# A change to a kernel

A Trainium2 kernel in Tile for eight cores. Each change is traced through the code before it is run; then its result is given, and at the end why.

## The inputs

From the reference program:

~~~python
D_MODEL = 1024
BATCH = 1
SEQ = 512
DEPTH = 1
N_HEADS = 8
HEAD_DIM = 64
ATTN_WIDTH = N_HEADS * HEAD_DIM
MOBA_BLOCK = 256
MOBA_TOPK = 3
Q_BLOCK = 128
POOL_WINDOWS = (2, 4, 8, 16)
N_POOL_GROUPS = 4
POOL_WIDTH = D_MODEL // 2
POOL_GROUP = POOL_WIDTH // N_POOL_GROUPS
N_BUCKETS = 32
MAX_DISTANCE = 128
D_FF = 2816
CONV_WIDTH = 3
N_BRANCHES = 2
ALPHA = (2.0 * DEPTH) ** 0.25
BETA = (8.0 * DEPTH) ** -0.25
LN_EPS = 1e-5
IN_COLS = 3 * ATTN_WIDTH + POOL_WIDTH + N_BRANCHES * D_MODEL
NEG = -1e30
kernel_name = "hybrid_moba_pool_gated_deepnorm"
_drawn_inputs = setup_float32
def setup_float32(seed: int = 0) -> dict:
    key = jax.random.key(0)
    ks = jax.random.split(key, 20)
    f32 = jnp.float32
    nrm = lambda k, shape, s: jax.random.normal(k, shape, f32) * s
    x = jax.random.normal(ks[0], (BATCH, SEQ, D_MODEL), f32)
    w_in = nrm(ks[1], (DEPTH, D_MODEL, IN_COLS), D_MODEL ** -0.5)
    col_scale = jnp.ones((IN_COLS,), f32).at[2 * ATTN_WIDTH:3 * ATTN_WIDTH].set(BETA)
    w_in = w_in * col_scale
    rel_bias = nrm(ks[2], (N_HEADS, N_BUCKETS), 0.5)
    w_pool_group = nrm(ks[3], (DEPTH, N_POOL_GROUPS, POOL_GROUP, POOL_GROUP), POOL_GROUP ** -0.5)
    pool_scale = 1.0 + nrm(ks[4], (DEPTH, POOL_WIDTH), 0.02)
    w_branch_attn = nrm(ks[5], (DEPTH, ATTN_WIDTH, D_MODEL), ATTN_WIDTH ** -0.5 * BETA)
    w_branch_pool = nrm(ks[6], (DEPTH, POOL_WIDTH, D_MODEL), POOL_WIDTH ** -0.5 * BETA)
    w_out = nrm(ks[7], (DEPTH, D_MODEL, D_MODEL), D_MODEL ** -0.5 * BETA)
    ln1_g = 1.0 + nrm(ks[8], (DEPTH, D_MODEL), 0.02)
    ln1_b = nrm(ks[9], (DEPTH, D_MODEL), 0.02)
    w_ffn_in = nrm(ks[10], (DEPTH, D_MODEL, 2 * D_FF), D_MODEL ** -0.5)
    conv_w = nrm(ks[11], (DEPTH, CONV_WIDTH, D_FF), CONV_WIDTH ** -0.5)
    conv_b = nrm(ks[12], (DEPTH, D_FF), 0.01)
    w_ffn_out = nrm(ks[13], (DEPTH, D_FF, D_MODEL), D_FF ** -0.5 * BETA)
    ln2_g = 1.0 + nrm(ks[14], (DEPTH, D_MODEL), 0.02)
    ln2_b = nrm(ks[15], (DEPTH, D_MODEL), 0.02)
    return {"x": x, "w_in": w_in, "rel_bias": rel_bias, "w_pool_group": w_pool_group,
            "pool_scale": pool_scale, "w_branch_attn": w_branch_attn, "w_branch_pool": w_branch_pool,
            "w_out": w_out, "ln1_g": ln1_g, "ln1_b": ln1_b, "w_ffn_in": w_ffn_in,
            "conv_w": conv_w, "conv_b": conv_b, "w_ffn_out": w_ffn_out,
            "ln2_g": ln2_g, "ln2_b": ln2_b}
def setup_float32(seed=0):
    import zlib
    import numpy as np
    out = dict(_drawn_inputs(seed))
    spreads = {}
    factors = {'rel_bias': 8.0,
     'pool_scale': 25.232,
     'w_branch_attn': 3.195,
     'ln1_g': 2.857,
     'ln1_b': 2.706,
     'conv_b': 22.808,
     'ln2_g': 8.253,
     'ln2_b': 8.231}
    for name, (base, spread) in spreads.items():
        noise = np.random.default_rng([zlib.crc32(name.encode()), seed]).standard_normal(out[name].shape)
        drawn = base * np.exp(spread * noise) if base else spread * noise
        out[name] = __import__('jax').numpy.asarray(drawn.astype(out[name].dtype))
    for name, factor in factors.items():
        out[name] = (out[name] * factor).astype(out[name].dtype)
    return out
def setup_inputs():
    return {k: jnp.asarray(v).astype(jnp.bfloat16) for k, v in setup_float32(0).items()}
~~~

## The kernel

This version passes the check below.

~~~python
import math
import ml_dtypes
import numpy as np
import concourse.bass as bass
from concourse import mybir
from concourse.libnrt import PhysicalAddress, logical_to_physical_core_id
from concourse.replica_groups import get_dma_mask_from_physical
BF = mybir.dt.bfloat16
F32 = mybir.dt.float32
ACT = mybir.ActivationFunctionType
ALU = mybir.AluOpType
AX = mybir.AxisListType
bf16 = ml_dtypes.bfloat16
S, D, H, HD = 512, 1024, 8, 64
FF = 2816
FC = FF // 8
NB = FC // 16
ALPHA = 2.0 ** 0.25
EPS = 1e-5
NF = 639
RA = 1.0 / ALPHA
def input_shard_spec():
    chip = ("core_a", "core_b", "hbm")
    return {"rel_bias": (chip, None), "w_branch_attn": (None, None, chip),
            "w_out": (None, None, "hbm"), "w_ffn_out": (None, None, chip)}
def _bucket_table():
    n = np.arange(0, 512)
    nf = np.maximum(n, 1).astype(np.float32)
    large = 16 + (np.log(nf / np.float32(16)) / np.float32(math.log(8.0)) * np.float32(16)).astype(np.int32)
    large = np.minimum(large, 31)
    return np.where(n < 16, n, large)
def _consts():
    bk = _bucket_table()
    oh = np.zeros((33, NF), np.float32)
    for i in range(NF):
        d = 511 - i
        if d < 0:
            oh[32, i] = 1
        else:
            oh[bk[d], i] = 1
    band = np.zeros((8, 128, 304), np.float32)
    k = np.arange(128)[:, None]
    j = np.arange(144)[None, :]
    for c in range(8):
        w = (2, 4, 8, 16)[c // 2]
        m = ((j - k >= 0) & (j - k < w)).astype(np.float32)
        dg = (j == k).astype(np.float32)
        first = m / np.minimum(j + 1, w) - dg
        fhi = first.astype(bf16).astype(np.float32)
        band[c, :, 0:144] = m / w - dg
        band[c, :, 144:288] = fhi
        band[c, :, 288:304] = (first - fhi)[:, :16]
    return oh.astype(bf16), band.astype(bf16)
def kernel(tc, ins, outs):
    nc = tc.nc
    out = outs[0]
    oneh_np, band_np = _consts()
    c_oneh = nc.inline_tensor(oneh_np, name="c_oneh")
    c_band = nc.inline_tensor(band_np, name="c_band")
    x, w_in = ins["x"], ins["w_in"]
    PSUM = bass.MemoryType.PSUM
    with (
        nc.allow_non_contiguous_dma(reason="small loads"),
        tc.tile_pool(name="w", bufs=1) as wp,
        tc.tile_pool(name="ps", bufs=8, space=PSUM) as pp,
    ):
        ctr = [0]
        def T(shape, dt=BF, name=None):
            ctr[0] += 1
            nm = name or f"t{ctr[0]}"
            return wp.tile(list(shape), dt, name=nm, tag=nm)
        def PS(shape=(128, 512), dt=F32):
            ctr[0] += 1
            return pp.tile(list(shape), dt, name=f"ps{ctr[0]}", tag="ps")
        def after(load, ev):
            tc.add_manual_dep(load.ins, ev.ins.name,
                              mybir.DependencyInfo(mybir.DependencyClass.Sync, mybir.DependencyReason.DATA),
                              reason="keep the DMA queues free for the exchange")
        nt = (8, 8, 6)
        mm = nc.tensor.matmul
        pid = nc.sync.partition_id()
        pair, side = pid // 2, pid % 2
        vpid = nc.vector.partition_id()
        vpair = vpid // 2
        xs = [T([128, D], name=f"x{i}") for i in range(4)]
        eye_t = T([128, 128], name="eye")
        anti_t = T([128, 128], name="anti")
        oneh = T([33, NF], name="oneh")
        rb = T([33, 1], name="rb")
        frow = T([1, NF + 1], name="frow")
        hank = T([128, 512], name="hank")
        wq = T([128, 8, 4, 64], name="wq")
        wg = T([128, 2, 8, 128], name="wg")
        band = T([128, 304], name="band")
        xo = T([128, 2, 256], name="xo")
        wpg = T([128, 4, 128], name="wpg")
        psc4 = T([4, 128], name="psc4")
        wbp = T([128, 4, 128], name="wbp")
        wba = T([128, 4, 128], name="wba")
        wo = T([128, 8, 512], name="wo")
        lnt = [T([128, 2, (256, 128)[i]], name=f"lnt{i}") for i in range(2)]
        cw4 = T([4, FC], name="cw4")
        wfi = T([128, 2, 8, FC], name="wfi")
        wfo = T([128, NB, 128], name="wfo")
        r_a = [T([128, 4, 256], name=f"r_a{i}") for i in range(2)]
        r_p = [T([128, 4, 256], name=f"r_p{i}") for i in range(2)]
        r_m = [T([128, 8, 64], name=f"r_m{i}") for i in range(2)]
        r_hh = [T([128, 2, 8, 2, 64], name=f"r_h{i}") for i in range(2)]
        r_h = [r_hh[k // 2][:, k % 2, :, :, :] for k in range(4)]
        r_g = [[T([128, n, 256], name=f"r_g{a}{i}") for i, n in enumerate(nt)] for a in range(2)]
        r_st = [T([128, 8, n, 6], F32, name=f"r_st{i}") for i, n in enumerate((2, 2, 1, 1, 1, 1))]
        r_fin = [T([128, 8, 128], name=f"r_fin{i}") for i in range(4)]
        shared = [*r_a, *r_p, *r_m, *r_hh, *r_g[0], *r_g[1], *r_st, *r_fin]
        eye, anti = eye_t[:], anti_t[:]
        with (
            tc.collective(replica_groups=[list(range(8))], shared_outs=[t[:] for t in shared], sems=20) as cc,
            tc.manual_schedule(),
        ):
            s_ap, s_m = [[cc.sems[0]] * 2, [cc.sems[1]] * 2], cc.sems[2:4]
            s_st, s_fin, s_h = cc.sems[4:10], cc.sems[10:14], cc.sems[14:17]
            s_g = [[cc.sems[17]] * 3, [cc.sems[18], *[cc.sems[19]] * 2]]
            wt = T([128, 256], name="wt")
            nc.vector.memset(wt[:], 0.0)
            nc.vector.memset(eye, 0.0)
            nc.vector.memset(anti, 0.0)
            nc.gpsimd.affine_select(out=eye, in_=eye, compare_op=ALU.not_equal, fill=1.0, base=0, pattern=[[-1, 128]], channel_multiplier=1)
            nc.gpsimd.affine_select(out=anti, in_=anti, compare_op=ALU.not_equal, fill=1.0, base=-127, pattern=[[1, 128]], channel_multiplier=1)
            eps = T([128, 1], F32, name="eps")
            nc.gpsimd.memset(eps[:], EPS * RA * RA)
            nc.vector.memset(rb[:], -1e30)
            nc.vector.memset(frow[:, NF:], 0.0)
            pidx = T([1, 4], F32, name="pidx")
            nc.vector.memset(pidx[:, bass.ds(vpair, 1)], 0.0)
            nc.scalar.dma_start(out=xs[1][:], in_=x[0, 128:256, :])
            nc.scalar.dma_start(out=rb[0:32, :], in_=ins["rel_bias"][0, :].unsqueeze(1))
            nc.scalar.dma_start(out=oneh[:], in_=c_oneh[:, :])
            nc.scalar.preload_act_table(ACT.Exp)
            chain = []
            def paced(ld):
                chain.append(ld)
                if len(chain) > depth[0]:
                    after(ld, chain[-1 - depth[0]])
                return ld
            depth = [4]
            def ldx(i):
                nc.sync.dma_start(out=xs[i][:], in_=x[0, i * 128:(i + 1) * 128, :])
            def ldq(t):
                nc.sync.dma_start(
                    out=wq[:, :, t, :],
                    in_=w_in[0, :, bass.ds(pid * 64 + t * 512, 64)].rearrange("(c p) n -> p c n", p=128))
            def ldg(t):
                nc.sync.dma_start(
                    out=wg[:, t, :, :],
                    in_=w_in[0, :, bass.ds(pid * 128 + 2048 + t * 1024, 128)].rearrange("(c p) n -> p c n", p=128))
            def ldo(c):
                paced(nc.sync.dma_start(
                    out=wo[:, 2 * c:2 * c + 2, :],
                    in_=ins["w_out"][0, c * 256:(c + 1) * 256, :].rearrange("(c p) n -> p c n", p=128)))
            def ldi(c2, s):
                paced(nc.sync.dma_start(
                    out=wfi[:, s, c2 * 2:(c2 + 1) * 2, :],
                    in_=ins["w_ffn_in"][0, c2 * 256:(c2 + 1) * 256, bass.ds(pid * FC + s * FF, FC)].rearrange("(c p) n -> p c n", p=128)))
            def ldln(i):
                nme = ("ln1_g", "ln1_b", "ln2_g", "ln2_b")[i]
                if i < 2:
                    src = ins[nme][0, bass.ds(side * 512, 512)].rearrange("(q n) -> q n", q=2).unsqueeze(1).to_broadcast([2, 64, 256])
                else:
                    src = ins[nme][0, bass.ds(pid * 128, 128)].unsqueeze(0).to_broadcast([128, 128])
                nc.sync.dma_start(out=lnt[i // 2][:, i % 2, :], in_=src)
            wfo_r = ins["w_ffn_out"][0].rearrange("(R f) n -> R f n", R=8)
            def ldwfo(t):
                src = wfo_r[:, 128 * t:128 * t + 16 * nt[t], :].rearrange("R (a b) n -> R a b n", a=16)
                paced(nc.sync.dma_start(out=wfo[:, 8 * t:8 * t + nt[t], :], in_=src.rearrange("R a b n -> R a (b n)")))
            warm_ps = PS()
            def warm(n):
                for _ in range(n):
                    mm(warm_ps[:, 0:256], wt[:, 0:128], wt[:], start=True, stop=True)
            xT = [T([128, 8, 128], name=f"xT{i}") for i in range(4)]
            qT = T([128, S], name="qT")
            kT = T([128, S], name="kT")
            nc.gpsimd.memset(qT[64:128, :], 0.0)
            nc.gpsimd.memset(kT[64:128, :], 0.0)
            def xtr(i):
                for c0, c1, cp in ((0, 5, nc.vector.tensor_copy), (5, 8, nc.scalar.copy)):
                    ps = PS([128, c1 - c0, 128], BF)
                    for c in range(c0, c1):
                        nc.tensor.transpose(ps[:, c - c0, :], xs[i][:, c * 128:(c + 1) * 128], eye)
                    cp(xT[i][:, c0:c1, :], ps[:])
            def qk(i):
                sl = slice(i * 128, (i + 1) * 128)
                ps = PS([128, 128])
                for c in range(8):
                    mm(ps[:], wq[:, c, 0:2, :], xT[i][:, c, :], start=(c == 0), stop=(c == 7))
                nc.scalar.mul(qT[0:64, sl], ps[0:64, :], 0.125)
                nc.scalar.copy(kT[0:64, sl], ps[64:128, :])
            ldx(0)
            ldq(0)
            ldq(1)
            ldx(2)
            warm(11)
            xtr(0)
            xtr(1)
            ldx(3)
            ldq(2)
            ldq(3)
            for i, n, cp in ((0, 320, nc.vector.tensor_copy), (320, NF - 320, nc.scalar.copy)):
                ps = PS()
                mm(ps[0:1, 0:n], rb[:], oneh[:, i:i + n], start=True, stop=True)
                cp(frow[:, i:i + n], ps[0:1, 0:n])
            f1 = frow[:, 0:512]
            hv = [list(q) for q in f1.ap]
            nc.sync.dma_start(out=hank[:], in_=bass.AP(tensor=f1.tensor, offset=f1.offset, ap=[hv[0], [1, 128], [1, 512]]))
            ldg(0)
            nc.sync.dma_start(out=band[:], in_=c_band[bass.ds(pid, 1), :, :].rearrange("o p f -> (o p) f"))
            nc.sync.dma_start(out=psc4[:], in_=ins["pool_scale"][0, :].rearrange("(g d) -> g d", g=4))
            nc.sync.dma_start(out=cw4[0:3, :], in_=ins["conv_w"][0, :, bass.ds(pid * FC, FC)])
            ldg(1)
            nc.sync.dma_start(out=cw4[3:4, :], in_=ins["conv_b"][:, bass.ds(pid * FC, FC)])
            ldln(0)
            ldln(1)
            nc.sync.dma_start(out=wpg[:], in_=ins["w_pool_group"][0].rearrange("g c d -> (g c) d").rearrange("(p b) d -> p b d", b=4))
            nc.sync.dma_start(out=wbp[:], in_=ins["w_branch_pool"][0, :, bass.ds(pid * 128, 128)].rearrange("(g p) n -> p g n", p=128))
            nc.sync.dma_start(out=wba[:], in_=ins["w_branch_attn"][0].rearrange("(p b) n -> p b n", b=4))
            ev = {}
            sps, pt_ps, o_ps, d_ps, vp_ps, g_ps = {}, {}, {}, {}, {}, {}
            nm = T([128, 4], F32, name="nm")
            P = {i: T([128, 128 * (i + 1)], name=f"P{i}") for i in range(4)}
            den = T([128, 4], F32, name="den")
            rinv = T([128, 4], F32, name="rinv")
            diag = T([128, 4, 128], name="diag")
            PT = {i: T([128, i + 1, 128], name=f"PT{i}") for i in range(4)}
            vpn = [T([128, 2, 128], name=f"vpn{a}") for a in range(2)]
            v1 = [t[:, :, 0:64] for t in vpn]
            pn = [t[:, :, 64:128] for t in vpn]
            tg = {(br, a): T([128, 256], name=f"tg{br}{a}") for br in range(2) for a in range(2)}
            dT = [T([128, 256], name=f"dT{a}") for a in range(2)]
            aT = [T([64, 256], name=f"aT{a}") for a in range(2)]
            m0, m1 = ([T([128, 256], name=f"{nme}{a}") for a in range(2)] for nme in ("m0", "m1"))
            mx = [T([128, 8, 64], name=f"mx{a}") for a in range(2)]
            def twice(ap):
                return ap.rearrange("p (P s) -> p P s", P=4).unsqueeze(2).to_broadcast([ap.shape[0], 4, 2, 64])
            def vp(i):
                a = i // 2
                if a not in vp_ps:
                    vp_ps[a] = PS([128, 2, 128])
                for c in range(8):
                    mm(vp_ps[a][:, i % 2, :], xT[i][:, c, :], wq[:, c, 2:4, :], start=(c == 0), stop=(c == 7))
            def vp_out(a):
                (nc.vector.tensor_copy, nc.scalar.copy)[a](vpn[a][:], vp_ps[a][:])
            def score_qk(i):
                n = 128 * (i + 1)
                ps = sps[i] = PS()
                mm(ps[:, 0:n], qT[:, i * 128:(i + 1) * 128], kT[:, 0:n], start=True, stop=False)
            def score_bias(i):
                n = 128 * (i + 1)
                mm(sps[i][:, 0:n], anti, hank[:, 384 - 128 * i:512], start=False, stop=True)
            def score(i):
                score_qk(i)
                score_bias(i)
            def smax(i):
                smax_m(i)
                smax_e(i)
            def smax_m(i):
                n = 128 * (i + 1)
                nc.vector.tensor_reduce(nm[:, i:i + 1], sps[i][:, 0:n], axis=AX.X, op=ALU.max, negate=True)
            def smax_e(i):
                n = 128 * (i + 1)
                nc.scalar.activation(P[i][:], sps[i][:, 0:n], ACT.Exp, bias=nm[:, i:i + 1], accum_out=den[:, i:i + 1])
            def sdiag(i):
                nc.vector.reciprocal(rinv[:, i:i + 1], den[:, i:i + 1])
                nc.vector.tensor_scalar(diag[:, i, :], eye, rinv[:, i:i + 1], 0.5 * RA, op0=ALU.mult, op1=ALU.mult)
            def ptr(i):
                pt_ps[i] = [PS([128, min(4, i + 1), 128])] if i < 3 else [PS([128, 2, 128]), PS([128, 2, 128])]
                for k in range(i + 1):
                    ps = pt_ps[i][0][:, k, :] if i < 3 else pt_ps[i][k // 2][:, k % 2, :]
                    mm(ps, P[i][:, k * 128:(k + 1) * 128], diag[:, i, :], start=True, stop=True)
            def pv(i, ks):
                a = i // 2
                if a not in o_ps:
                    o_ps[a] = PS([128, 256])
                for k in ks:
                    mm(o_ps[a][0:64, (i % 2) * 128:(i % 2 + 1) * 128], v1[k // 2][:, k % 2, :], PT[i][:, k, :],
                       start=(k == 0), stop=(k == i), tile_position=(0, 0), skip_group_check=True)
            def gate(br, a, c0=0, c1=8):
                if c0 == 0:
                    g_ps[br, a] = PS([128, 256])
                for c in range(c0, c1):
                    for i in range(2):
                        mm(g_ps[br, a][:, i * 128:(i + 1) * 128], wg[:, br, c, :], xT[2 * a + i][:, c, :],
                           start=(c == 0 and i == 0), stop=(c == 7 and i == 1), skip_group_check=True)
                if c1 == 8:
                    nc.scalar.activation(tg[br, a][:], g_ps[br, a][:], ACT.Tanh, scale=0.5)
            def send_a(a):
                ev["a", a] = (nc.vector.tensor_copy, nc.scalar.copy)[a](aT[a][:], o_ps[a][0:64, :])
                cc.remote_dma_broadcast_einops(r_a[a][:], aT[a][:], remote_sem=s_ap[a][0],
                                               repeat="R (a b) s -> S (R a) b s", sizes=dict(b=4))
            def diff_pv(a):
                i = 2 * a + 1
                d_ps[a] = ps = PS([128, 256])
                def d(lw, rw, c0, **kw):
                    mm(ps[64:128, c0:c0 + rw.shape[1]], lw, rw, tile_position=(0, 64), skip_group_check=True, **kw)
                if a == 0:
                    d(pn[0][:, 0, :], band[:, 144:288], 0, start=True, stop=False)
                    pv(i, (0,))
                    d(pn[0][:, 0, :], band[:, 288:304], 0, start=False, stop=False)
                else:
                    d(pn[1][:, 0, :], band[:, 0:144], 0, start=True, stop=False)
                    pv(i, (0,))
                    d(pn[0][:, 1, :], band[:, 128:144], 0, start=False, stop=False)
                d(pn[a][:, 1, :], band[:, 0:128], 128, start=False, stop=True)
                pv(i, range(1, i + 1))
                ev["d", a] = nc.scalar.copy(dT[a][64:128, :], ps[64:128, :])
                cc.remote_dma_broadcast_einops(r_p[a][:], dT[a][64:128, :], remote_sem=s_ap[a][1],
                                               repeat="R (a b) s -> S (R a) b s", sizes=dict(b=4))
            def branch_pool(a):
                if a == 1:
                    cc.wait_inc(s_ap[1][0], 32, acquire=[r_p[1][:], r_a[1][:]])
                yp = PS([128, 256])
                for b in range(4):
                    mm(yp[:], wc[:, b, :], r_p[a][:, b, :], start=(b == 0), stop=(b == 3))
                nc.vector.scalar_tensor_tensor(m1[a][:], tg[1, a][:], 1.0, yp[:], op0=ALU.add, op1=ALU.mult)
            def branch_mm(a):
                ya = PS([128, 256])
                for b in range(4):
                    mm(ya[:], wba[:, b, :], r_a[a][:, b, :], start=(b == 0), stop=(b == 3))
                return ya
            def branch_att(a, ya):
                nc.vector.scalar_tensor_tensor(m0[a][:], tg[0, a][:], 1.0, ya[:], op0=ALU.add, op1=ALU.mult)
            def branch_mix(a):
                ev["m", a] = nc.vector.tensor_tensor(mx[a][:].rearrange("p (P d) s -> p P d s", d=2), twice(m0[a][:]), twice(m1[a][:]), op=ALU.add)
                cc.remote_dma_broadcast_einops(r_m[a][:], mx[a][:], remote_sem=s_m[a], rearrange="R p S s -> S p R s")
            qk(0)
            qk(1)
            xtr(2)
            score_qk(0)
            xtr(3)
            qk(2)
            score_qk(1)
            qk(3)
            vp(0)
            score_bias(1)
            smax(1)
            score_bias(0)
            smax(0)
            score(3)
            sdiag(1)
            sdiag(0)
            vp(1)
            vp_out(0)
            gate(0, 0, 0, 4)
            ptr(1)
            nc.vector.tensor_copy(PT[1][:], pt_ps[1][0][:])
            score(2)
            ptr(0)
            gate(0, 0, 4, 6)
            nc.vector.tensor_copy(PT[0][:], pt_ps[0][0][:])
            diff_pv(0)
            pv(0, (0,))
            send_a(0)
            ldo(0)
            after(chain[-1], ev["a", 0])
            ldln(2)
            ldo(1)
            ldln(3)
            for q in range(2):
                nc.sync.dma_start(out=xo[q * 64:(q + 1) * 64, :, :],
                                  in_=x[0].rearrange("(a t) n -> t a n", a=2)[bass.ds(pair * 64, 64), :, bass.ds(side * 512 + q * 256, 256)])
            ldo(2)
            ldo(3)
            smax_m(3)
            gate(0, 0, 6, 8)
            gate(1, 0, 0, 3)
            sc_ps = PS([128, 4, 4], BF)
            nc.tensor.transpose(sc_ps[:, 0, :], psc4[:], eye_t[0:4, 0:4])
            psc = T([128, 4], name="psc")
            nc.vector.tensor_copy(psc[:], sc_ps[:, 0, :])
            wt_ps = PS([128, 4, 128], BF)
            for b in range(4):
                nc.tensor.transpose(wt_ps[:, b, :], wpg[:, b, :], eye)
            wpT = T([128, 4, 128], name="wpT")
            nc.scalar.copy(wpT[:], wt_ps[:])
            smax_e(3)
            sw = T([128, 4, 128], name="sw")
            nc.vector.tensor_tensor(sw[:], wbp[:], psc[:].unsqueeze(2).to_broadcast([128, 4, 128]), op=ALU.mult)
            smax(2)
            gate(1, 0, 3, 8)
            vp(2)
            wc_ps = PS([128, 4, 128])
            for b in range(4):
                for g in range(4):
                    mm(wc_ps[32 * g:32 * g + 32, b, :], wpT[:, b, 32 * g:32 * g + 32], sw[:, g, :],
                       start=True, stop=True, tile_position=(0, 32 * g), skip_group_check=True)
            wc = T([128, 4, 128], name="wc")
            nc.vector.tensor_scalar(wc[:], wc_ps[:], 0.5 * RA, None, op0=ALU.mult)
            sdiag(3)
            sdiag(2)
            vp(3)
            vp_out(1)
            cc.wait_inc(s_ap[0][0], 32, acquire=[r_p[0][:], r_a[0][:]])
            ya = branch_mm(0)
            branch_att(0, ya)
            branch_pool(0)
            branch_mix(0)
            ptr(3)
            nc.scalar.copy(PT[3][:, 2:4, :], pt_ps[3][1][:])
            nc.scalar.copy(PT[3][:, 0:2, :], pt_ps[3][0][:])
            ptr(2)
            nc.vector.tensor_copy(PT[2][:], pt_ps[2][0][:])
            gate(0, 1)
            diff_pv(1)
            pv(2, range(3))
            send_a(1)
            gate(1, 1, 0, 4)
            def z_start(r, ws):
                z = PS([128, 256])
                for i, w in enumerate(ws):
                    mm(z[:], w, r, start=(i == 0), stop=False, skip_group_check=True)
                return z
            def z_add(z, lw, rw, last):
                for q in range(2):
                    mm(z[q * 64:(q + 1) * 64, :], lw, rw[:, q * 256:(q + 1) * 256],
                       start=False, stop=last, tile_position=(0, 64 * q), skip_group_check=True)
            class Norm:
                def __init__(self, z, ln, a):
                    self.z, self.ln, self.k = z, ln, 2 * ln + a
                    nme = f"l{ln}{a}"
                    self.m = T([128, 2], F32, name=nme + "m")
                    self.mu = self.m[:, 0:1]
                    self.st = T([128, 6], F32, name=nme + "st")
                    self.rs = T([128, 1], F32, name=nme + "rs")
                    self.t = T([128, 256], name=nme + "t")
                    self.o = T([128, 256], name=nme + "o")
                def stats(self):
                    ev["st", self.k] = nc.vector.bn_stats(self.st[:], self.z[:])
                def share(self):
                    r = r_st[self.k]
                    for dst, src in ((r[:, :, 0, :], self.st[:]), (r[64:128, :, 1, :], self.st[0:64, :]), (r[0:64, :, 1, :], self.st[64:128, :])):
                        cc.remote_dma_broadcast_einops(dst, src, remote_sem=s_st[self.k], repeat="R p s -> S p R s")
                def gather(self):
                    cc.wait_inc(s_st[self.k], 48, acquire=[r_st[self.k][:]])
                def mean(self):
                    r = r_st[self.k][:].rearrange("p (P h) w s -> p P (h w s)", h=2)[:, bass.ds(vpair, 1), :]
                    nc.vector.bn_aggr(self.m[:], r.rearrange("p o (g s) -> p (o g) s", s=6))
                    nc.scalar.activation(self.rs[:], self.m[:, 1:2], ACT.Abs_reciprocal_sqrt, bias=eps[:])
                def center(self):
                    nc.vector.scalar_tensor_tensor(self.t[:], self.z[:], self.mu, lnt[self.ln][:, 0, :], op0=ALU.subtract, op1=ALU.mult)
                def scale(self, i, n):
                    sl = slice(i * n, (i + 1) * n)
                    nc.vector.scalar_tensor_tensor(self.o[:, sl], self.t[:, sl], self.rs[:], lnt[self.ln][:, 1, sl], op0=ALU.mult, op1=ALU.add)
            class RowNorm:
                def __init__(self, zs, js, k):
                    self.zs, self.js, self.k, n = zs, js, k, len(js)
                    nme = f"r{k}"
                    self.m = T([128, n, 2], F32, name=nme + "m")
                    self.st = T([128, n, 6], F32, name=nme + "st")
                    self.rs = T([128, n], F32, name=nme + "rs")
                    self.t = T([128, n, 128], name=nme + "t")
                    for i, j in enumerate(js):
                        o2[j] = T([128, 128], name=f"o2{j}")
                def stats(self):
                    for i, z in enumerate(self.zs):
                        nc.vector.bn_stats(self.st[:, i, :], z)
                def share(self):
                    cc.remote_dma_broadcast_einops(r_st[self.k][:], self.st[:], remote_sem=s_st[self.k], repeat="R p n s -> S p R n s")
                def mean(self):
                    cc.wait_inc(s_st[self.k], 16, acquire=[r_st[self.k][:]])
                    for i in range(len(self.js)):
                        nc.vector.bn_aggr(self.m[:, i, :], r_st[self.k][:, :, i, :])
                    nc.scalar.activation(self.rs[:], self.m[:, :, 1], ACT.Abs_reciprocal_sqrt, bias=eps[:])
                def center(self):
                    for i, z in enumerate(self.zs):
                        nc.vector.scalar_tensor_tensor(self.t[:, i, :], z, self.m[:, i, 0:1], lnt[1][:, 0, :], op0=ALU.subtract, op1=ALU.mult)
                def scale(self):
                    for i, j in enumerate(self.js):
                        nc.vector.scalar_tensor_tensor(o2[j][:], self.t[:, i, :], self.rs[:, i:i + 1], lnt[1][:, 1, :], op0=ALU.mult, op1=ALU.add)
            o2 = {}
            hres = [T([128, 256], name=f"hres{a}") for a in range(2)]
            def residual(a):
                src = r_hh[a][:].rearrange("p i (P h) q s -> p i h q P s", h=2)
                src = src[:, bass.ds(vpid % 2, 1), bass.ds(vpid // 4, 1), bass.ds(vpid // 2 % 2, 1), :, :]
                nc.vector.tensor_copy(hres[a][:].rearrange("p (P s) -> p P s", P=4), src.rearrange("p i h q P s -> p (i h q P) s"))
            def z2_start(z, a, i):
                mm(z, hres[a][:, i * 128:(i + 1) * 128], eye, start=True, stop=False, skip_group_check=True)
            z1 = [z_start(xo[:, 0, :], [eye])]
            def project(a):
                cc.wait_inc(s_m[a], 16, acquire=[r_m[a][:]])
                for c in range(8):
                    z_add(z1[a], r_m[a][:, c, :], wo[:, c, :], c == 7)
            A = Norm(z1[0], 0, 0)
            def hsend(a, i):
                hps = PS([128, 128], BF)
                nc.tensor.transpose(hps[:], h1[a][:, i * 128:(i + 1) * 128], eye)
                hT = T([128, 2, 64], name=f"hT{a}{i}")
                ev["h", a, i] = (nc.scalar.copy, nc.vector.tensor_copy)[a](hT[:].rearrange("p q r -> p (q r)"), hps[:])
                k = a * 2 + i
                cc.remote_dma_broadcast_einops(r_h[k][:], hT[:], remote_sem=s_h[min(k, 2)], repeat="R p q s -> S p R q s")
            fps, cv, tail, ge, gT = {}, {}, {}, {}, {}
            def ffn_in(a, s, t, i):
                n = nt[t] * 16
                if (a, s, t) not in fps:
                    fps[a, s, t] = PS([128, 256])
                r = r_h[2 * a + i][:].rearrange("p (P h) q s -> p h q P s", h=2)
                for h in range(2):
                    for q in range(2):
                        mm(fps[a, s, t][0:n, :], wfi[:, s, 4 * h + 2 * q + i, 128 * t:128 * t + n], r[:, h, q, :, :],
                           start=(i == 0 and h == 0 and q == 0), stop=(i == 1 and h == 1 and q == 1))
            def conv(a, t):
                n = nt[t] * 16
                ps = fps[a, 0, t]
                c = cv[a, t] = T([128, 256], F32, name=f"cv{a}{t}")
                nc.scalar.activation(c[0:n, :], ps[0:n, :], ACT.Identity, bias=cw[0:n, t, 3:4], scale=cw[0:n, t, 2:3])
                if a == 0:
                    tail[t] = T([128, 2], F32, name=f"tail{t}")
                    nc.vector.tensor_copy(tail[t][0:n, :], ps[0:n, 254:256])
                def tap(k, d):
                    nc.vector.scalar_tensor_tensor(c[0:n, d:], ps[0:n, 0:256 - d], cw[0:n, t, k:k + 1], c[0:n, d:], op0=ALU.mult, op1=ALU.add)
                    if a == 1:
                        nc.vector.scalar_tensor_tensor(c[0:n, 0:d], tail[t][0:n, 2 - d:2], cw[0:n, t, k:k + 1], c[0:n, 0:d], op0=ALU.mult, op1=ALU.add)
                tap(1, 1)
                tap(0, 2)
            def gelu(a, t):
                n = nt[t] * 16
                ge[a, t] = T([128, 256], BF, name=f"ge{a}{t}")
                nc.scalar.activation(ge[a, t][0:n, :], cv[a, t][0:n, :], ACT.Gelu)
            def glu(a, t):
                n = nt[t] * 16
                g = gT[a, t] = T([n, 256], BF, name=f"gT{a}{t}")
                nc.vector.scalar_tensor_tensor(g[:], fps[a, 1, t][0:n, :], RA, ge[a, t][0:n, :], op0=ALU.mult, op1=ALU.mult)
                cc.remote_dma_broadcast_einops(r_g[a][t][:], g[:], remote_sem=s_g[a][t],
                                               repeat="R (a b) s -> S (R a) b s", sizes=dict(a=16))
            project(0)
            A.stats()
            A.share()
            gate(1, 1, 4, 8)
            gates = {(0, 0): ev["m", 0], (0, 1): ev["a", 1], (0, 3): ev["st", 0]}
            for s in range(2):
                for c2 in range(4):
                    if (s, c2) < (1, 2):
                        ldi(c2, s)
                        if (s, c2) in gates:
                            after(chain[-1], gates[s, c2])
            nc.scalar.preload_act_table(ACT.Abs_reciprocal_sqrt)
            nc.scalar.preload_act_table(ACT.Abs_reciprocal_sqrt)
            branch_pool(1)
            ya = branch_mm(1)
            A.gather()
            A.mean()
            branch_att(1, ya)
            A.center()
            z1.append(z_start(xo[:, 1, :], [eye]))
            B = Norm(z1[1], 0, 1)
            h1 = [A.o, B.o]
            cw_ps = PS([128, 3, 4], BF)
            cw = T([128, 3, 4], F32, name="cw")
            for t in range(3):
                nc.tensor.transpose(cw_ps[0:16 * nt[t], t, :], cw4[:, 128 * t:128 * t + 16 * nt[t]], eye_t[0:4, 0:4])
            branch_mix(1)
            warm(8)
            A.scale(0, 128)
            A.scale(1, 128)
            nc.vector.tensor_copy(cw[:, 0:2, :], cw_ps[:, 0:2, :])
            nc.vector.tensor_copy(cw[0:96, 2, :], cw_ps[0:96, 2, :])
            hsend(0, 0)
            hsend(0, 1)
            ldi(2, 1)
            after(chain[-1], ev["h", 0, 1])
            project(1)
            B.stats()
            for k in range(2):
                cc.wait_inc(s_h[k], 16, acquire=[r_h[k][:]])
            ffn_in(0, 0, 0, 0)
            B.share()
            ldi(3, 1)
            after(chain[-1], ev["st", 1])
            for t in range(3):
                ldwfo(t)
                after(chain[-1], ev["st", 1])
            ffn_in(0, 0, 1, 0)
            ffn_in(0, 0, 2, 0)
            ffn_in(0, 0, 0, 1)
            B.gather()
            B.mean()
            B.center()
            B.scale(0, 128)
            B.scale(1, 128)
            nc.scalar.preload_act_table(ACT.Gelu)
            ffn_in(0, 0, 1, 1)
            ffn_in(0, 0, 2, 1)
            hsend(1, 0)
            hsend(1, 1)
            ffn_in(0, 1, 0, 0)
            ffn_in(0, 1, 0, 1)
            cc.wait_inc(s_h[2], 32, acquire=[r_h[k][:] for k in range(2, 4)])
            for t in range(3):
                conv(0, t)
            gelu(0, 0)
            glu(0, 0)
            for t in range(1, 3):
                gelu(0, t)
                for i in range(2):
                    ffn_in(0, 1, t, i)
                glu(0, t)
            residual(0)
            for i in range(2):
                ffn_in(1, 0, 0, i)
            conv(1, 0)
            for i in range(2):
                ffn_in(1, 0, 1, i)
            conv(1, 1)
            gelu(1, 0)
            for i in range(2):
                ffn_in(1, 1, 0, i)
            glu(1, 0)
            for i in range(2):
                ffn_in(1, 0, 2, i)
            conv(1, 2)
            gelu(1, 1)
            for i in range(2):
                ffn_in(1, 1, 1, i)
            glu(1, 1)
            gelu(1, 2)
            nc.scalar.preload_act_table(ACT.Abs_reciprocal_sqrt)
            for i in range(2):
                ffn_in(1, 1, 2, i)
            glu(1, 2)
            residual(1)
            def ffn_out(z, a, i, t):
                if i == 0:
                    if a == 1 and t < 2:
                        cc.wait_inc(s_g[1][t], (16, 32)[t], acquire=[r[:] for r in (r_g[1][0:1], r_g[1][1:3])[t]])
                    elif t == 0:
                        cc.wait_inc(s_g[0][0], 48, acquire=[r[:] for r in r_g[0]])
                for b in range(nt[t]):
                    mm(z, r_g[a][t][:, b, i * 128:(i + 1) * 128], wfo[:, 8 * t + b, :],
                       start=False, stop=(t == 2 and b == nt[2] - 1), skip_group_check=True)
            def deliver(j):
                cc.remote_dma_broadcast_einops(r_fin[j][:], o2[j][:], remote_sem=s_fin[j], repeat="R p f -> S p R f")
                cc.wait_inc(s_fin[j], 16, acquire=[r_fin[j][:]])
                nc.sync.dma_start(out=out[0, 128 * j:128 * (j + 1), :], in_=r_fin[j][:].rearrange("p R f -> p (R f)"))
            def deliver_direct(js):
                for arm in tc.SwitchCoreId([mybir.EngineType.Pool, mybir.EngineType.SP]):
                    rank = arm.logical % 8
                    chip = arm.logical - rank
                    dst = logical_to_physical_core_id(chip)
                    pa = PhysicalAddress.from_phys(dst)
                    for j in js:
                        cc.remote_dma(r_fin[j][:, rank, :], o2[j][:],
                                      remote_sem=s_fin[j], pid=pa.pnc, routing_id=pa.rid,
                                      dma_engine_mask=get_dma_mask_from_physical(arm.pa.phys, dst))
                    if rank == 0:
                        inc = sum(bin(get_dma_mask_from_physical(logical_to_physical_core_id(chip + r), dst)).count("1") for r in range(8))
                        for j in js:
                            cc.wait_inc(s_fin[j], inc, acquire=[r_fin[j][:]])
                            nc.sync.dma_start(out=out[0, 128 * j:128 * (j + 1), :], in_=r_fin[j][:].rearrange("p R f -> p (R f)"))
            def finish(n):
                n.center()
                n.scale()
            N = []
            for j in range(4):
                z = PS([128, 128])[:]
                z2_start(z, j // 2, j % 2)
                for t in range(3):
                    ffn_out(z, j // 2, j % 2, t)
                if j == 2:
                    N[j - 1].mean()
                N.append(RowNorm([z], (j,), 2 + j))
                N[j].stats()
                N[j].share()
                if j in (1, 3):
                    N[j - 1].mean()
                if j > 0:
                    finish(N[j - 1])
                    if j < 3:
                        deliver(j - 1)
            N[3].mean()
            finish(N[3])
            deliver_direct((2, 3))
~~~

## The check

Each version is built for the chip and then run in the instruction-level simulator with its race detector on. The run must end, and the outputs must be finite and agree with the reference within bounds. A version can fail by a data race, a semaphore race, a deadlock, NaN or inf, wrong values, a read of memory that it has not written, or a refusal by the build. The simulator fills memory that was never written with NaN and refuses most reads of bytes that still belong to an earlier tile. Tile gives a tile its slot at its first write; tiles of one tag take their slots in the order in which the code first writes them, while other ready work may be reordered; a deadlock over slots is found when the kernel is built.

## Change 1, to the kernel above

~~~diff
--- before.py
+++ after.py
@@ -214,12 +214,10 @@
             nc.sync.dma_start(out=band[:], in_=c_band[bass.ds(pid, 1), :, :].rearrange("o p f -> (o p) f"))
             nc.sync.dma_start(out=psc4[:], in_=ins["pool_scale"][0, :].rearrange("(g d) -> g d", g=4))
             nc.sync.dma_start(out=cw4[0:3, :], in_=ins["conv_w"][0, :, bass.ds(pid * FC, FC)])
+            nc.sync.dma_start(out=wpg[:], in_=ins["w_pool_group"][0].rearrange("g c d -> (g c) d").rearrange("(p b) d -> p b d", b=4))
+            nc.sync.dma_start(out=wbp[:], in_=ins["w_branch_pool"][0, :, bass.ds(pid * 128, 128)].rearrange("(g p) n -> p g n", p=128))
             ldg(1)
             nc.sync.dma_start(out=cw4[3:4, :], in_=ins["conv_b"][:, bass.ds(pid * FC, FC)])
-            ldln(0)
-            ldln(1)
-            nc.sync.dma_start(out=wpg[:], in_=ins["w_pool_group"][0].rearrange("g c d -> (g c) d").rearrange("(p b) d -> p b d", b=4))
-            nc.sync.dma_start(out=wbp[:], in_=ins["w_branch_pool"][0, :, bass.ds(pid * 128, 128)].rearrange("(g p) n -> p g n", p=128))
             nc.sync.dma_start(out=wba[:], in_=ins["w_branch_attn"][0].rearrange("(p b) n -> p b n", b=4))
             ev = {}
             sps, pt_ps, o_ps, d_ps, vp_ps, g_ps = {}, {}, {}, {}, {}, {}
@@ -357,19 +355,15 @@
             diff_pv(0)
             pv(0, (0,))
             send_a(0)
-            ldo(0)
-            after(chain[-1], ev["a", 0])
-            ldln(2)
-            ldo(1)
-            ldln(3)
             for q in range(2):
-                nc.sync.dma_start(out=xo[q * 64:(q + 1) * 64, :, :],
-                                  in_=x[0].rearrange("(a t) n -> t a n", a=2)[bass.ds(pair * 64, 64), :, bass.ds(side * 512 + q * 256, 256)])
-            ldo(2)
-            ldo(3)
-            smax_m(3)
+                xl = nc.sync.dma_start(out=xo[q * 64:(q + 1) * 64, :, :],
+                                       in_=x[0].rearrange("(a t) n -> t a n", a=2)[bass.ds(pair * 64, 64), :, bass.ds(side * 512 + q * 256, 256)])
+                after(xl, ev["a", 0])
+            for c in range(4):
+                ldo(c)
+            for i in range(4):
+                ldln(i)
             gate(0, 0, 6, 8)
-            gate(1, 0, 0, 3)
             sc_ps = PS([128, 4, 4], BF)
             nc.tensor.transpose(sc_ps[:, 0, :], psc4[:], eye_t[0:4, 0:4])
             psc = T([128, 4], name="psc")
@@ -379,12 +373,11 @@
                 nc.tensor.transpose(wt_ps[:, b, :], wpg[:, b, :], eye)
             wpT = T([128, 4, 128], name="wpT")
             nc.scalar.copy(wpT[:], wt_ps[:])
-            smax_e(3)
             sw = T([128, 4, 128], name="sw")
             nc.vector.tensor_tensor(sw[:], wbp[:], psc[:].unsqueeze(2).to_broadcast([128, 4, 128]), op=ALU.mult)
-            smax(2)
-            gate(1, 0, 3, 8)
+            smax(3)
             vp(2)
+            gate(1, 0)
             wc_ps = PS([128, 4, 128])
             for b in range(4):
                 for g in range(4):
@@ -392,25 +385,23 @@
                        start=True, stop=True, tile_position=(0, 32 * g), skip_group_check=True)
             wc = T([128, 4, 128], name="wc")
             nc.vector.tensor_scalar(wc[:], wc_ps[:], 0.5 * RA, None, op0=ALU.mult)
+            smax(2)
+            cc.wait_inc(s_ap[0][0], 32, acquire=[r_p[0][:], r_a[0][:]])
+            ya = branch_mm(0)
             sdiag(3)
+            branch_att(0, ya)
+            branch_pool(0)
+            branch_mix(0)
             sdiag(2)
             vp(3)
             vp_out(1)
-            cc.wait_inc(s_ap[0][0], 32, acquire=[r_p[0][:], r_a[0][:]])
-            ya = branch_mm(0)
-            branch_att(0, ya)
-            branch_pool(0)
-            branch_mix(0)
             ptr(3)
             nc.scalar.copy(PT[3][:, 2:4, :], pt_ps[3][1][:])
             nc.scalar.copy(PT[3][:, 0:2, :], pt_ps[3][0][:])
             ptr(2)
             nc.vector.tensor_copy(PT[2][:], pt_ps[2][0][:])
             gate(0, 1)
-            diff_pv(1)
-            pv(2, range(3))
-            send_a(1)
-            gate(1, 1, 0, 4)
+            nc.scalar.preload_act_table(ACT.Abs_reciprocal_sqrt)
             def z_start(r, ws):
                 z = PS([128, 256])
                 for i, w in enumerate(ws):
@@ -491,7 +482,7 @@
                 hps = PS([128, 128], BF)
                 nc.tensor.transpose(hps[:], h1[a][:, i * 128:(i + 1) * 128], eye)
                 hT = T([128, 2, 64], name=f"hT{a}{i}")
-                ev["h", a, i] = (nc.scalar.copy, nc.vector.tensor_copy)[a](hT[:].rearrange("p q r -> p (q r)"), hps[:])
+                ev["h", a, i] = nc.vector.tensor_copy(hT[:].rearrange("p q r -> p (q r)"), hps[:])
                 k = a * 2 + i
                 cc.remote_dma_broadcast_einops(r_h[k][:], hT[:], remote_sem=s_h[min(k, 2)], repeat="R p q s -> S p R q s")
             fps, cv, tail, ge, gT = {}, {}, {}, {}, {}
@@ -531,21 +522,19 @@
             project(0)
             A.stats()
             A.share()
-            gate(1, 1, 4, 8)
-            gates = {(0, 0): ev["m", 0], (0, 1): ev["a", 1], (0, 3): ev["st", 0]}
-            for s in range(2):
-                for c2 in range(4):
-                    if (s, c2) < (1, 2):
-                        ldi(c2, s)
-                        if (s, c2) in gates:
-                            after(chain[-1], gates[s, c2])
-            nc.scalar.preload_act_table(ACT.Abs_reciprocal_sqrt)
-            nc.scalar.preload_act_table(ACT.Abs_reciprocal_sqrt)
-            branch_pool(1)
-            ya = branch_mm(1)
+            diff_pv(1)
+            pv(2, range(3))
+            send_a(1)
+            gate(1, 1, 0, 7)
+            gates = {0: ev["m", 0], 3: ev["a", 1]}
+            for c2 in range(4):
+                ldi(c2, 0)
+                if c2 in gates:
+                    after(chain[-1], gates[c2])
             A.gather()
             A.mean()
-            branch_att(1, ya)
+            nc.scalar.preload_act_table(ACT.Tanh)
+            gate(1, 1, 7, 8)
             A.center()
             z1.append(z_start(xo[:, 1, :], [eye]))
             B = Norm(z1[1], 0, 1)
@@ -555,41 +544,43 @@
             for t in range(3):
                 nc.tensor.transpose(cw_ps[0:16 * nt[t], t, :], cw4[:, 128 * t:128 * t + 16 * nt[t]], eye_t[0:4, 0:4])
             branch_mix(1)
-            warm(8)
             A.scale(0, 128)
             A.scale(1, 128)
+            hsend(0, 0)
+            hsend(0, 1)
+            branch_pool(1)
+            branch_att(1, branch_mm(1))
+            branch_mix(1)
+            nc.scalar.preload_act_table(ACT.Abs_reciprocal_sqrt)
             nc.vector.tensor_copy(cw[:, 0:2, :], cw_ps[:, 0:2, :])
             nc.vector.tensor_copy(cw[0:96, 2, :], cw_ps[0:96, 2, :])
-            hsend(0, 0)
-            hsend(0, 1)
-            ldi(2, 1)
-            after(chain[-1], ev["h", 0, 1])
+            warm(4)
+            for c2 in range(4):
+                ldi(c2, 1)
+                after(chain[-1], ev["h", 0, 1])
+            for k in range(2):
+                cc.wait_inc(s_h[k], 16, acquire=[r_h[k][:]])
+            for t in range(3):
+                ffn_in(0, 0, t, 0)
             project(1)
             B.stats()
-            for k in range(2):
-                cc.wait_inc(s_h[k], 16, acquire=[r_h[k][:]])
-            ffn_in(0, 0, 0, 0)
             B.share()
-            ldi(3, 1)
-            after(chain[-1], ev["st", 1])
+            depth[0] = 3
             for t in range(3):
                 ldwfo(t)
                 after(chain[-1], ev["st", 1])
-            ffn_in(0, 0, 1, 0)
-            ffn_in(0, 0, 2, 0)
-            ffn_in(0, 0, 0, 1)
+            for t in range(3):
+                ffn_in(0, 0, t, 1)
             B.gather()
             B.mean()
             B.center()
             B.scale(0, 128)
             B.scale(1, 128)
             nc.scalar.preload_act_table(ACT.Gelu)
-            ffn_in(0, 0, 1, 1)
-            ffn_in(0, 0, 2, 1)
+            ffn_in(0, 1, 0, 0)
+            ffn_in(0, 1, 0, 1)
             hsend(1, 0)
             hsend(1, 1)
-            ffn_in(0, 1, 0, 0)
-            ffn_in(0, 1, 0, 1)
             cc.wait_inc(s_h[2], 32, acquire=[r_h[k][:] for k in range(2, 4)])
             for t in range(3):
                 conv(0, t)
~~~

### Trace

1. Hunks in order.
 - Loads: `wpg` and `wbp` move ahead of `ldg(1)`; `ldln(0)` and `ldln(1)` leave.
 - After `send_a(0)`: the `xo` loads get an edge to `ev["a", 0]`; `ldo(0..3)` and `ldln(0..3)` follow; `smax_m(3)` and part of `gate(1, 0)` move.
 - Pool weights: `smax(3)` replaces the split pair; `vp(2)` goes before the whole `gate(1, 0)`; `smax(2)` goes after `wc`.
 - Branch 0: the `s_ap[0]` wait, `ya`, mix and send go ahead of `sdiag(2)`, `vp(3)` and `vp_out(1)`.
 - `diff_pv(1)`, `pv(2, ...)` and `send_a(1)` move behind `A.share()`; `gate(1, 1)` splits 7 + 1.
 - `hsend` always copies on VectorE.
 - `ldi` gates change. `branch_pool(1)`, `branch_mm(1)` and `branch_att(1)` leave their place before `A.center()`.
 - Last hunk: `hsend(0, *)`, `branch_pool(1)`, `branch_att(1, branch_mm(1))` and a `branch_mix(1)` are added after `A.scale`; an unchanged `branch_mix(1)` stands above them. `project(1)` moves, `depth[0] = 3` is added, and `ffn_in` calls are reordered.

2. Loads. Does any reader precede its load? `wpg` is read by the `wt_ps` transposes and `wbp` by `sw`, both later. `lnt[0]` is read first in `A.center()`, after all four `ldln`. `xo` is read first by `z_start(xo[:, 0, :], [eye])`, later still. `xl` is bound by the `dma_start` on the preceding line, and `after(xl, ev["a", 0])` uses an event already set by `send_a(0)`. These close by position.

3. Pacing. With `depth` 4, `ldo(0..3)` fill `chain[0..3]` without edges. `ldi(0,0)` is entry 4 and waits for entry 0; `ldi(3,0)` is entry 7 and waits for entry 3. `gates` names `ev["m", 0]`, set in `branch_mix(0)`, and `ev["a", 1]`, set in `send_a(1)`, now before this loop. Four more `ldi` take entries 8 to 11 behind `ev["h", 0, 1]`, set by `hsend(0, 1)` above. `ldwfo` entries 12 to 14 at depth 3 wait on entries 9 to 11. Every edge points backward, so no cycle arises here.

4. Softmax. `smax(3)` reads `sps[3]`, written by `score(3)`, then `sdiag(3)` follows. `smax(2)` precedes `sdiag(2)`. `diag[:, 2, :]` and `P[2]` exist before `ptr(2)`. `vp(2)` makes `vp_ps[1]`, `vp(3)` fills its second half, and `vp_out(1)` copies both. `diff_pv(1)` reads `pn[1]` after that. These orders hold.

5. PSUM slots, eight of tag "ps". Around `wc_ps` the live tiles are `warm_ps`, `sps[3]`, `sps[2]`, `vp_ps[1]`, `g_ps[1, 0]` and `wc_ps`: six, since `sc_ps` and `wt_ps` have been copied out. At `branch_mm(0)`, `sps[2]` has its last read in `smax(2)` just above; `warm_ps`, `vp_ps[1]`, `ya` and `yp` remain. Around `gate(1, 1)` there are `warm_ps`, `z1[0]`, `d_ps[1]`, `o_ps[1]` and `g_ps[1, 1]`. After `warm(4)` the matmuls hold `z1[1]`, three `fps[0, 0, *]`, then `fps[0, 1, 0]`, and two `hps`: seven. No allocation needs a ninth.

6. Gate split. `gate(1, 1, 0, 7)` begins at `c0 == 0` and allocates; `gate(1, 1, 7, 8)` runs c = 7 with `stop` at i = 1 and then `ACT.Tanh` into `tg[1, 1]`. The start flag is given only at c = 0, i = 0. The Trainium skill states, on PSUM, that a matmul with that flag clears the bits of the whole bank over its quadrants. The second half then overwrites where bits are clear, and c = 1 to 7 accumulate. `tg[1, 1]` is written before `branch_pool(1)` reads it. This is sound.

7. Branch 1, the moved producers. Who writes `m0[1]` and `m1[1]`? Only `nc.vector.scalar_tensor_tensor(m0[a][:], ...)` in `branch_att` and the like line with `m1[a][:]` in `branch_pool`, each called once with a = 1. Both calls formerly stood before `A.center()`. Now the order is: `A.mean()`, tanh preload, `gate(1, 1, 7, 8)`, `A.center()`, `z_start`, `cw_ps` transposes, `branch_mix(1)`, `A.scale` twice, `hsend` twice, `branch_pool(1)`, `branch_att(1, branch_mm(1))`, `branch_mix(1)`.

8. Is the first `branch_mix(1)` really still present? The diff prints it as a context line just above the removed `warm(8)`, and the added one is a separate line. So the function runs twice with a = 1.

9. First run of it: `nc.vector.tensor_tensor(mx[a][:]..., twice(m0[a][:]), twice(m1[a][:]), op=ALU.add)` reads all 256 columns of `m0[1]` and `m1[1]`. These tiles have their own tags (`m01`, `m11`) with one buffer and were never written: `m0[0]` and `m1[0]` are different tiles. Could the read be made to follow the later write? A dependency is taken from the accesses traced before the instruction, and the later `scalar_tensor_tensor` is at most a write after this read. The code is also inside `tc.manual_schedule()`. Nothing supplies values, and a tile has no slot until its first write. The read therefore touches memory never written, on every core and every schedule.

10. What follows, were it to get past? The first mix broadcasts `mx[1]` to `r_m[1]` with `s_m[1]`, then the second broadcasts again. `project(1)` waits once: `cc.wait_inc(s_m[a], 16, ...)`. Branch 0 meets that wait with one broadcast from all cores, so branch 1 now brings twice the increments. The wait could be met by the first round alone, or by a mixture, while the second round still writes `r_m[1]` under the `z_add` reads. That is a semaphore race and a data race, but downstream of step 9.

11. Remaining places. `branch_pool(1)` keeps `cc.wait_inc(s_ap[1][0], 32, ...)` ahead of both reads of `r_p[1]` and `r_a[1]`, since `branch_mm(1)` comes after it. `hsend`'s VectorE copy from bf16 PSUM into SBUF is a legal read for that engine. `ffn_in(0, 0, t, 0)` follows the `s_h[0]` and `s_h[1]` waits. `cw` is written before `conv`.

12. Weighing. The stale `branch_mix(1)` is certain and first: it consumes `m0[1]` and `m1[1]` before either has a writer. The doubled increments on `s_m[1]` come later and need the run to continue. Whether the complaint arises while building or as uninitialised bytes in simulation, its nature is a read of memory never written. The version is forecast to fail by that read.

Verdict before the run: it reads memory that it has not written, or goes out of bounds (chance of passing: 2 in 100).

### Result

The version read memory that it had not written, or went out of bounds.

~~~text
concourse.bass_interp.WorkerFailure: Worker process crashed during simulation: 1 (exit code 1), 4 (exit code 1), 5 (exit code 1), 8 (exit code 1)
Worker 1 raised RuntimeError: Attempt to read data for sbuf tensor m01_267 (id: 86) accessed memory that's uninitialized
(The other workers' errors are in this exception's `raised`, and on stderr.)
~~~

## Trying a fix

Step 9 of the trace found this fault, with steps 7 and 8. Tensor `m01_267` (id 86) is `m0[1]`, unwritten at the first `branch_mix(1)`; worker 1 raised it, and workers 4, 5 and 8 crashed too. Only the stale call must go.

~~~diff
--- before.py
+++ after.py
@@ -544,5 +544,4 @@
             for t in range(3):
                 nc.tensor.transpose(cw_ps[0:16 * nt[t], t, :], cw4[:, 128 * t:128 * t + 16 * nt[t]], eye_t[0:4, 0:4])
-            branch_mix(1)
             A.scale(0, 128)
             A.scale(1, 128)
~~~

The one remaining `branch_mix(1)` follows `branch_pool(1)` and `branch_att(1, branch_mm(1))`, so both inputs are written. It sends `mx[1]` once, so `s_m[1]` gains the 16 that `project(1)` waits for. No tile or PSUM slot is added. A second fault in the reordered loads, gates or PSUM use could have been hidden, but the recount shows at most seven live slots and only backward edges. Chance of passing: 92 in 100.

The patched version passed the check.

The run confirms that deleting the early `branch_mix(1)` clears the failure and that no other failure lay behind it; the patched version was not run on a chip. The patch cures the fault: every remaining read of `m0[1]` and `m1[1]` has its writers above it. It adds no order and gives up no part of the change. The reordered loads, gates and PSUM use passed together; no run tested any of them alone.

## Why change 1 failed

The rule comes from the check: a `tensor_tensor` that reads an SBUF tile never written is refused, and a writer further down the program cannot supply the bytes. Before the change, `branch_pool(1)` and `branch_att(1, ya)` stood above the only `branch_mix(1)`.

A chip would be harmed likewise (not run): the early call would send sums of leftover bytes to every core's `r_m[1]`, and both broadcasts would add to `s_m[1]`, 32 in all against the single declared 16, so `project(1)` could read the first round's data.

The trace in hindsight. Steps 8 and 9 decided it. Step 2 misplaces one read: `z1 = [z_start(xo[:, 0, :], [eye])]` stands before `A.center()`, not "later still"; it does come after the `xo` loads, so nothing hangs on it. Step 5's seven after `warm(4)` is an upper bound: `warm_ps` has its last use in `warm(4)`, before all of those tiles but `z1[1]`, which `z_start` writes first above it, and `z1[1]` has its last read in `B.center()`, ahead of the two `hps`. The six around `wc_ps` are too many as well: `sps[3]` has its last read in `smax(3)`, above `wc_ps`. Its conclusion stands. Step 10's second fault, doubled sends on `s_m[1]`, is absent from the patched version, which has one call. The pass also settles the doubts over pacing, PSUM slots and the gate split, for the simulator.

To carry over. When a change moves the calls that write a tile and adds the consumer call after them, check that the old consumer call was removed: a context line left in the diff runs before its producers and also repeats its broadcast.
